# A change to a kernel

A Trainium2 kernel in Tile. Each change is traced through the code before it is run; then its result is given, and at the end why.

## The inputs

From the reference program:

~~~python
D_MODEL = 1024
BATCH = 1
SEQ = 256
DEPTH = 1
MEM_LEN = 256
CHUNK = 64
ML_HEADS = 4
ML_DV = D_MODEL // ML_HEADS
ML_DQK = ML_DV // 2
ML_QK_W = ML_HEADS * ML_DQK
ML_V_W = ML_HEADS * ML_DV
GDN_DK = 128
GDN_DV = 128
GDN_QK_HEADS = D_MODEL // GDN_DK
GDN_V_HEADS = 2 * GDN_QK_HEADS
GDN_QK_W = GDN_QK_HEADS * GDN_DK
GDN_V_W = GDN_V_HEADS * GDN_DV
GDN_CONV_CH = 2 * GDN_QK_W + GDN_V_W
CONV_K = 4
XA_HEADS = 4
XA_DH = D_MODEL // XA_HEADS
N_EXPERTS = 32
TOP_K = 4
D_EXPERT = D_MODEL
SWIGLU_LIMIT = 7.0
SWIGLU_ALPHA = 1.702
MOE_BLOCK = 256
DN_ALPHA = (2 * DEPTH) ** 0.25
DN_BETA = (8 * DEPTH) ** -0.25
LN_EPS = 1e-5
RMS_EPS = 1e-6
IN_SPLITS = (ML_QK_W, ML_QK_W, ML_V_W, ML_V_W, 2 * ML_HEADS,
             GDN_CONV_CH, GDN_V_W, GDN_V_HEADS, GDN_V_HEADS, D_MODEL, D_MODEL)
IN_W = sum(IN_SPLITS)
kernel_name = 'hybrid_mlstm_gdn_xattn_moe_deepnorm'
~~~

The reference program's inputs, by name, type and shape:

~~~text
x: float32 [1, 256, 1024]
mem: float32 [1, 256, 1024]
ln_in_g: float32 [1024]
ln_in_b: float32 [1024]
w_in: float32 [1, 1024, 11304]
ml_gate_bias: float32 [1, 8]
ml_norm_g: float32 [1, 1024]
gdn_conv_w: float32 [1, 4, 4096]
gdn_a_log: float32 [1, 16]
gdn_dt_bias: float32 [1, 16]
gdn_norm_g: float32 [1, 128]
w_branch_ml: float32 [1, 1024, 1024]
w_branch_gdn: float32 [1, 2048, 1024]
w_mix_out: float32 [1, 1024, 1024]
ln1_g: float32 [1, 1024]
ln1_b: float32 [1, 1024]
xa_wq: float32 [1, 1024, 1024]
xa_wk: float32 [1, 1024, 1024]
xa_wv: float32 [1, 1024, 1024]
xa_wo: float32 [1, 1024, 1024]
ln2_g: float32 [1, 1024]
ln2_b: float32 [1, 1024]
w_router: float32 [1, 1024, 32]
b_router: float32 [1, 32]
w_gu: float32 [1, 32, 1024, 2048]
b_gu: float32 [1, 32, 2048]
w_dn: float32 [1, 32, 1024, 1024]
b_dn: float32 [1, 32, 1024]
ln3_g: float32 [1, 1024]
ln3_b: float32 [1, 1024]
~~~

## The kernel

This version passes the check below. Parts that the changes do not touch are left out, as marked.

~~~python
from contextlib import ExitStack
import concourse.bass as bass
import concourse.tile as tile
from concourse import mybir
from concourse._compat import with_exitstack
F32 = mybir.dt.float32
F32R = mybir.dt.float32r
BF16 = mybir.dt.bfloat16
I32 = mybir.dt.int32
U32 = mybir.dt.uint32
AF = mybir.ActivationFunctionType
OP = mybir.AluOpType
AX = mybir.AxisListType
PSUM = bass.MemoryType.PSUM
DRAM = bass.MemoryType.DRAM
S = 256
D = 1024
KT = 8
CH = 64
NCH = S // CH
HQ = 8
HV = 16
MH = 4
NE = 32
CAP = 64
ALPHA = 2.0 ** 0.25
NEG = -1.0e30
RING = 20
GM_AT = []
IY = 6
LN1Y = 1
FA = 10
NXV = 4
FQ = 6
GM_PRE = 3
MQ0, MK0, MV0, MO0, MIF0 = 0, 512, 1024, 2048, 3072
CV0, GZ0, GA0, GM0, GG0 = 3080, 7176, 9224, 9256, 10280
class Block:
    def __init__(self, w2d, r0, c0, x, tm=False, first=True, last=True, evac=None, before=None, after=None):
        self.w2d, self.r0, self.c0, self.x, self.tm = w2d, r0, c0, x, tm
        self.first, self.last, self.evac, self.before, self.after = first, last, evac, before, after
        self.ps, self.half_evac = None, None
@with_exitstack
def tile_layer(ctx: ExitStack, tc: tile.TileContext, A, out, stop=None):
    nc = tc.nc
    x2 = A["x"][0]
    mem2 = A["mem"][0]
    w_in = A["w_in"][0]
    ctx.enter_context(tc.manual_schedule())
    const = ctx.enter_context(tc.tile_pool(name="const", bufs=1))
    keep = ctx.enter_context(tc.tile_pool(name="keep", bufs=1))
    dram = ctx.enter_context(tc.tile_pool(name="dram", bufs=1, space=DRAM))
    pctx = ctx.enter_context(ExitStack())
    psum = pctx.enter_context(tc.tile_pool(name="psum", bufs=1, space=PSUM))
    sm = ctx.enter_context(tc.tile_pool(name="small", bufs=2))
    rctx = ctx.enter_context(ExitStack())
    wpool = rctx.enter_context(tc.tile_pool(name="wpool", bufs=1, side="right"))
    act1 = rctx.enter_context(tc.tile_pool(name="act1", bufs=6, side="right"))
    tmp = rctx.enter_context(tc.tile_pool(name="tmp", bufs=9, side="right"))
    lctx = ctx.enter_context(ExitStack())
    act2 = lctx.enter_context(tc.tile_pool(name="act2", bufs=9))
    mk_pool = lctx.enter_context(tc.tile_pool(name="mix_small", bufs=1))
    def ps_proj(name):
        return psum.tile([128, 512], F32, name=name, tag="pp", bufs=3)
    def ps_misc(name):
        return psum.tile([128, 512], F32, name=name, tag="pt", bufs=5)
    def a1(shape, dt, name):
        return act1.tile(shape, dt, name=name, tag="a1")
    def a2(shape, dt, name):
        return act2.tile(shape, dt, name=name, tag="a2")
    def t2(shape, name, dt=F32):
        return tmp.tile(shape, dt, name=name, tag="t2")
    def bcast_row(dst, ap1d):
        nc.gpsimd.dma_start(dst, bass.AP(tensor=ap1d.tensor, offset=ap1d.offset, ap=[[0, 128], [1, D]]))
    def dump(t):
        nc.sync.dma_start(out[0].rearrange("(t p) d -> p t d", p=128), t)
    blocks = []
    sides = []
    def load(b):
        b.raw = wpool.tile([128, KT, 256], F32, name="w_raw", tag="w_raw", bufs=2)
        for kh in range(2):
            r0 = b.r0 + kh * 512
            nc.sync.dma_start(b.raw[:, 4 * kh:4 * kh + 4],
                              b.w2d[r0:r0 + 512, b.c0:b.c0 + 256].rearrange("(k p) c -> p k c", p=128))
        b.hi, b.lo = [], []
    def split_part(b, c):
        if b.tm:
            shape, raw = [128, 4, 256], b.raw[:, 4 * c:4 * c + 4]
        else:
            shape, raw = [128, KT, 128], b.raw[:, :, c * 128:(c + 1) * 128]
        sp = wpool.tile([128, 2] + shape[1:], F32R, name="w_sp", tag="w_sp", bufs=4)
        hi, lo = sp[:, 0], sp[:, 1]
        nc.scalar.copy(hi, raw)
        nc.vector.tensor_sub(lo, raw, hi)
        b.hi.append(hi)
        b.lo.append(lo)
    def half(b, c):
        xh, xl = b.x
        if b.ps is None:
            if b.last and not b.half_evac:
                b.ps = ps_proj("ps_proj").rearrange("p (c t) -> p c t", c=2)
            else:
                b.ps = [ps_proj("ps_proj0")[:, :256], ps_proj("ps_proj1")[:, :256]]
        cs = slice(c * 128, (c + 1) * 128)
        o = b.ps[c] if isinstance(b.ps, list) else b.ps[:, c]
        for k in range(KT):
            st, sp = b.first and k == 0, b.last and k == KT - 1
            if b.tm:
                wh, wl = b.hi[k // 4][:, k % 4], b.lo[k // 4][:, k % 4]
                nc.tensor.matmul(o, xh[:, k, cs], wh, start=st, stop=False, skip_group_check=True)
                nc.tensor.matmul(o, xh[:, k, cs], wl, start=False, stop=False, skip_group_check=True)
                nc.tensor.matmul(o, xl[:, k, cs], wh, start=False, stop=sp, skip_group_check=True)
            else:
                wh, wl = b.hi[c][:, k], b.lo[c][:, k]
                nc.tensor.matmul(o, wh, xh[:, k], start=st, stop=False, skip_group_check=True)
                nc.tensor.matmul(o, wh, xl[:, k], start=False, stop=False, skip_group_check=True)
                nc.tensor.matmul(o, wl, xh[:, k], start=False, stop=sp, skip_group_check=True)
    def step_sides():
        for g in list(sides):
            try:
                next(g)
            except StopIteration:
                sides.remove(g)
    def drain(g):
        if g in sides:
            for _ in g:
                pass
            sides.remove(g)
    def spawn(g):
        sides.append(g)
        try:
            next(g)
        except StopIteration:
            sides.remove(g)
        return g
    def run_blocks(seq, ahead=()):
        full = list(seq) + list(ahead)
        def get(i):
            return full[i] if i < len(full) else None
        prev = None
        for i, b in enumerate(seq):
            for c in range(2):
                if c == 0:
                    for j in (i, i + 1, i + 2):
                        nb = get(j)
                        if nb is not None and not hasattr(nb, "raw"):
                            load(nb)
                    while len(b.hi) < 2:
                        split_part(b, len(b.hi))
                nb = get(i + 1)
                if nb is not None and len(nb.hi) == c:
                    split_part(nb, c)
                if c == 0 and b.before:
                    b.before()
                if not b.first and c == 0:
                    b.ps = full[i - 1].ps if i else prev_ps
                half(b, c)
                step_sides()
                if c == 0 and prev is not None and prev.last and prev.evac:
                    spawn(prev.evac(prev.ps))
                    prev = None
                if b.half_evac:
                    b.half_evac(b.ps[c], c)
            prev = b
        if prev is not None and prev.evac:
            spawn(prev.evac(prev.ps))
    def evac_now(gen):
        for _ in gen:
            pass
    ident = const.tile([128, 128], F32, name="ident")
    imj = const.tile([128, 128], F32, name="imj")
    nc.gpsimd.iota(imj, pattern=[[1, 128]], base=0, channel_multiplier=-1, allow_small_or_imprecise_dtypes=True)
    nc.vector.tensor_scalar(ident, imj, 0.0, None, op0=OP.is_equal)
    ones = const.tile([128, 128], F32, name="ones")
    nc.vector.memset(ones, 1.0)
    eps_ln = const.tile([128, 1], F32, name="eps_ln")
    nc.vector.memset(eps_ln, 1e-5)
    eps_rms = const.tile([128, 1], F32, name="eps_rms")
# ... lines 179 to 182 left out
    hres = keep.tile([128, 2, D], F32, name="hres")
# ... lines 184 to 186 left out
    def ln_norm(gb, mv, split_t=False):
        sd = sm.tile([128, 2], F32, name="ln_sd")
        nc.scalar.activation(sd, mv[:, :, 1], AF.Sqrt, bias=eps_ln)
        rs = sm.tile([128, 2], F32, name="ln_rs")
        nc.vector.reciprocal(rs, sd)
        for t in range(2):
            nc.vector.scalar_tensor_tensor(hres[:, t], hres[:, t], mv[:, t, 0:1], gb[:, 0], op0=OP.subtract, op1=OP.mult)
            nc.vector.scalar_tensor_tensor(hres[:, t], hres[:, t], rs[:, t:t + 1], gb[:, 1], op0=OP.mult, op1=OP.add)
            yield
    def transpose_split(src, hi, lo):
        for kp in range(KT // 2):
            ps = ps_misc("ps_tr").rearrange("p (k t) -> p k t", k=2)
            for k in range(2):
                for t in range(2):
                    nc.tensor.transpose(ps[:, k, t * 128:(t + 1) * 128],
                                        src[:, t, (2 * kp + k) * 128:(2 * kp + k + 1) * 128], ident)
            nc.scalar.copy(hi[:, 2 * kp:2 * kp + 2], ps)
            nc.vector.tensor_sub(lo[:, 2 * kp:2 * kp + 2], ps, hi[:, 2 * kp:2 * kp + 2])
            yield
    def small_params():
        P = {}
        P["smif"] = mk_pool.tile([128, KT, 8], F32, name="smif")
        P["sgab"] = mk_pool.tile([128, KT, 32], F32, name="sgab")
        nc.gpsimd.dma_start(P["smif"], w_in[:, MIF0:MIF0 + 8].rearrange("(k p) c -> p k c", p=128))
        nc.gpsimd.dma_start(P["sgab"], w_in[:, GA0:GA0 + 32].rearrange("(k p) c -> p k c", p=128))
        rb = P["rb"] = mk_pool.tile([128, 2], F32, name="rb")
        nc.gpsimd.memset(rb, 0.0)
        def col(dst, ap, off, n, step):
            nc.gpsimd.dma_start(dst, bass.AP(tensor=ap.tensor, offset=ap.offset + off, ap=[[step, n], [1, 1]]))
# ... lines 216 to 226 left out
    P = small_params()
# ... lines 228 to 231 left out
    mask128 = mk_pool.tile([128, 128], F32, name="mask128")
    nc.vector.tensor_scalar(mask128, imj, 0.0, NEG, op0=OP.is_lt, op1=OP.mult)
    mask_t = mk_pool.tile([128, CH], F32, name="mask_t")
    mask_n = mk_pool.tile([128, CH], F32, name="mask_n")
# ... lines 236 to 239 left out
    sel_m = mk_pool.tile([MH, MH, 128], F32, name="sel_m")
    nc.vector.tensor_copy(sel_m, ident[:MH, :MH][:, :, None].to_broadcast([MH, MH, 128]))
    sel_p = a2([16, HQ, 2, 64], F32, "sel_p")
    r16 = mk_pool.tile([16, 2, HQ], F32, name="r16")
    nc.vector.tensor_copy(r16, ident[:16, :16].rearrange("r (p h) -> r p h", p=2))
    nc.vector.tensor_copy(sel_p, r16.rearrange("r p h -> r h p")[:, :, :, None].to_broadcast([16, HQ, 2, 64]))
    rst = mk_pool.tile([96, 2, 3, HQ], F32, name="rst")
# ... lines 247 to 249 left out
    sgn = mk_pool.tile([128, 1], F32, name="sgn")
# ... lines 251 to 263 left out
    kT_d = dram.tile([128, KT * S], F32, name="kT_d")
    C = {}
    def gen_ln_in():
        st = sm.tile([128, 2, 2, 6], F32, name="ln_st0")
        mv = sm.tile([128, 2, 2], F32, name="ln_mv0")
        for t in range(2):
            for i in range(2):
                nc.vector.bn_stats(st[:, t, i], hres[:, t, i * 512:(i + 1) * 512])
            nc.vector.bn_aggr(mv[:, t], st[:, t])
        yield
        yield from ln_norm(gb_in, mv)
        yield from transpose_split(hres, hT_hi, hT_lo)
    def ev_xk(u):
        def f(ps):
            nc.scalar.copy(kT_sp[:, 2 * u:2 * u + 2], ps)
            if u == 3:
                nc.gpsimd.dma_start(kT_d, kT_sp.rearrange("p k t -> p (k t)"))
            return
            yield
        return f
    def gen_rows():
        fac = mk_pool.tile([128, 1], F32, name="fac")
        nc.scalar.activation(fac, P["rb"][:, 1:2], AF.Exp)
        nc.vector.tensor_scalar(fac, fac, -1.0, None, op0=OP.mult)
        rb = P["rb"]
        nc.scalar.copy(wsm_hi, wsm)
        nc.vector.tensor_sub(wsm_lo, wsm, wsm_hi)
        pv = ps_misc("ps_vec")
        nc.tensor.transpose(pv[:, 0:128], P["cw_r"], ident)
        nc.tensor.transpose(pv[:, 128:137], P["ng_r"], ident[:9, :9])
        cw = C["cw"] = mk_pool.tile([128, 4, 32], F32, name="cw")
        nc.vector.tensor_copy(cw, pv[:, 0:128].rearrange("p (j t) -> p j t", j=4))
        ng = C["ng"] = mk_pool.tile([128, 9], F32, name="ng")
        nc.vector.tensor_copy(ng, pv[:, 128:137])
        yield
        ps = ps_misc("ps_small")
# ... lines 300 to 303 left out
        stack = C["stack"] = mk_pool.tile([96, S], F32, name="stack")
        nc.vector.memset(stack, 0.0)
        L = slice(64, 112)
        R = a2([128, 8, S], F32, "row_tmp")
# ... lines 308 to 327 left out
        nc.vector.tensor_tensor_scan(cum[L], dmul[L], rows[L], 0.0, op0=OP.mult, op1=OP.add)
        nc.scalar.copy(stack[0:16], cum[96:112])
        nc.vector.tensor_copy(stack[64:80].rearrange("r (c i) -> r c i", i=CH),
                              cum[96:112].rearrange("r (c i) -> r c i", i=CH)[:, :, CH - 1:CH].to_broadcast([16, NCH, CH]))
        nc.scalar.copy(bcum, cum[64:68])
        yield
        yield
# ... lines 335 to 339 left out
        mc = C["mc"] = mk_pool.tile([MH, S], F32, name="mc")
# ... lines 341 to 348 left out
        gcol = C["gcol"] = mk_pool.tile([128, NCH, 3, HQ], F32, name="gcol")
        nc.vector.tensor_copy(gcol, pg)
        edec = C["edec"] = mk_pool.tile([128, NCH, HQ], F32, name="edec")
        nc.vector.tensor_sub(edec, gcol[:, :, 2], gcol[:, :, 0])
        nc.scalar.activation(edec, edec, AF.Exp)
        egam = C["egam"] = mk_pool.tile([128, NCH, HQ], F32, name="egam")
# ... lines 355 to 365 left out
        egt = C["egt"] = mk_pool.tile([128, NCH, HV], F32, name="egt")
        nc.scalar.activation(egt, pe1, AF.Exp)
        mflo = C["mflo"] = mk_pool.tile([128, 2, MH], F32, name="mflo")
        nc.scalar.activation(mflo, pc[:, :, 1], AF.Exp, scale=-1.0)
        mcol = C["mcol"] = mk_pool.tile([128, 2, MH], F32, name="mcol")
        nc.vector.tensor_copy(mcol, pc[:, :, 0])
    def gen_decay():
# ... lines 373 to 390 left out
        for hp in range(2):
            ms = slice(16 * hp, 16 * hp + 16)
            nc.scalar.activation(en2[:, ms], en2[:, ms], AF.Exp)
            nc.scalar.activation(et2[:, ms], et2[:, ms], AF.Exp)
    kq, vP, kdt = [], [], []
    ssk = mk_pool.tile([128, HQ, NCH], F32, name="ssk")
    ssq = mk_pool.tile([128, HQ, NCH], F32, name="ssq")
    b2 = mk_pool.tile([128, NCH, HQ], F32, name="b2")
    begam = mk_pool.tile([128, NCH, HQ], F32, name="begam")
    rbeta = mk_pool.tile([128, NCH, HQ], F32, name="rbeta")
    def conv_taps(ps, ch0):
        cw = C["cw"]
        y = t2([128, 2, S], "cv_y")
        for c in range(2):
            nc.scalar.activation(y[:, c], ps[:, c], AF.Copy, scale=cw[:, 3, ch0 + c:ch0 + c + 1])
        for j in range(1, 4):
            for c in range(2):
                nc.vector.scalar_tensor_tensor(y[:, c, j:], ps[:, c, :S - j], cw[:, 3 - j, ch0 + c:ch0 + c + 1],
                                               y[:, c, j:], op0=OP.mult, op1=OP.add)
        return y
    def ev_k(u, is_q):
        def f(ps):
            if not kq:
                for i in range(2):
                    kq.append(a2([128, 4, NCH, 2, CH], F32, f"kq{i}"))
                    kdt.append(a2([128, 4, NCH, 128], F32, f"kdt{i}"))
            y = conv_taps(ps, 2 * u + (0 if is_q else 8))
            yield
            kd = a1([128, 2, 8, 128], F32, "kdup")
# ... lines 420 to 423 left out
            g, h0 = u // 2, 2 * (u % 2)
            nc.gpsimd.tensor_copy(kq[g][:, h0:h0 + 2, :, int(is_q)].rearrange("p h c i -> p (h c) i"),
                                  dup[:, :, :, 0].rearrange("p h c i -> p (h c) i"))
            sq = kd[:, 1]
# ... lines 428 to 431 left out
            for m in range(8):
                nc.tensor.matmul(p[:, m:m + 1], sq[:, m], ones[:, 0:1], start=True, stop=True)
            nc.vector.tensor_copy((ssq if is_q else ssk)[:, 2 * u:2 * u + 2], p[:, 0:8].rearrange("p (h c) -> p h c", h=2))
            if is_q:
                return
# ... lines 437 to 445 left out
    def gen_kk():
        e_t, e_n, gcol = C["e_t"], C["e_n"], C["gcol"]
        t = sm.tile([128, NCH, HQ], F32, name="b2_t")
# ... lines 449 to 455 left out
        for hh in range(HQ):
            pk = ps_misc("ps_kk").rearrange("p (c w i) -> p c w i", c=NCH, w=2)
            kv = kq[hh // 4][:, hh % 4]
            for c in range(NCH):
                for par in range(2):
# ... lines 461 to 466 left out
    def gen_inv():
        a_n = C["e_n"]
        an2 = a_n.rearrange("p h c j -> p (h c) j")
        a_d = dram.tile([4, 32, 32, 32], F32, name="a_d")
# ... lines 471 to 493 left out
        xt_d = dram.tile([4, 32, 32, 32], F32, name="xt_d")
        x_d = dram.tile([2, 32, 32, 32], F32, name="x_d")
# ... lines 496 to 544 left out
    oss = mk_pool.tile([128, NCH, HQ], F32, name="oss")
    def gen_scan():
# ... lines 547 to 550 left out
        for c in range(NCH):
            V = {}
            def key_state(g):
                gs = slice(4 * g, 4 * g + 4)
                p = ps_misc("ps_ks").rearrange("p (h d) -> p h d", h=4)
                for k in range(4):
                    for par in range(2):
                        nc.tensor.matmul(p[par * 64:par * 64 + 64, k], kq[g][:, k, c, 0], st[:, 4 * g + k, par],
                                         start=True, stop=True)
                t1 = t2([128, 4, 128], "sc_t")
                nc.vector.tensor_mul(t1, p, begam[:, c, gs][:, :, None].to_broadcast([128, 4, 128]))
                nc.vector.tensor_sub(vP[g][:, :, c], vP[g][:, :, c], t1)
            def solve(g):
# ... lines 564 to 569 left out
                V[g] = t2([128, 4, 128], "vn")
                nc.scalar.copy(V[g], p)
                if c:
                    p = ps_misc("ps_qs").rearrange("p (h d) -> p h d", h=4)
                    for k in range(4):
                        for par in range(2):
                            nc.tensor.matmul(p[par * 64:par * 64 + 64, k], kq[g][:, k, c, 1], st[:, 4 * g + k, par],
                                             start=True, stop=True)
                    nc.vector.tensor_mul(vP[g][:, :, c], p, egam[:, c, gs][:, :, None].to_broadcast([128, 4, 128]))
            def update(g):
                gs = slice(4 * g, 4 * g + 4)
                if c + 1 < NCH:
# ... lines 582 to 585 left out
                    for par in range(2):
# ... lines 587 to 590 left out
                        if c:
                            nc.vector.tensor_add(st[:, gs, par], st[:, gs, par], p)
                        else:
                            nc.vector.tensor_copy(st[:, gs, par], p)
            def output(g):
# ... lines 596 to 602 left out
                if c:
                    nc.vector.tensor_add(o, o, p)
                else:
                    nc.vector.tensor_copy(o, p)
                osq = t2([128, 4, 128], "o_sq")
# ... lines 608 to 622 left out
        t = sm.tile([128, NCH, HQ], F32, name="os_t")
# ... lines 624 to 638 left out
    M = {}
    def ev_mqk(u):
        def f(ps):
            if "qk" not in M:
                M["qk"] = a1([128, 2, MH, S], F32, "mqk")
            nc.scalar.activation(M["qk"][:, u // 2, 2 * (u % 2):2 * (u % 2) + 2], ps, AF.Copy,
                                 scale=1.0 if u < 2 else 128.0 ** -0.5)
            return
            yield
        return f
    def ev_mv(u):
        def f(ps):
            if "v" not in M:
                M["v"] = a1([128, 2, MH, 256], F32, "mvt")
            nc.scalar.copy(M["v"][:, :, u], ps)
            return
            yield
        return f
    def gen_mlstm():
        mqk, mvt, mc, mcol, mflo = M["qk"], M["v"], C["mc"], C["mcol"], C["mflo"]
        hm = M["h"] = a1([128, 2, D], F32, "hm")
        v4 = mk_pool.tile([128, 3, MH, 2], F32, name="ml_v")
        E = {}
# ... lines 662 to 675 left out
        def values(hd):
# ... lines 677 to 679 left out
            for t in range(2):
                pj = [e[:, 0:128]] if t == 0 else [e[:, 128:256], e[:, 256:384]]
                for jt, p in enumerate(pj):
                    nc.tensor.matmul(pn[:, t], p, mvt[:, jt, hd], start=jt == 0, stop=jt == t)
# ... lines 684 to 708 left out
    def ev_gm(u):
        def f(ps):
            if "gm" not in M:
                M["gm"] = a1([128, KT, S], F32, "gm")
            nc.scalar.activation(M["gm"][:, 2 * u:2 * u + 2], ps, AF.Sigmoid)
            return
            yield
        return f
    def ev_mo(u):
        def f(ps):
# ... lines 719 to 734 left out
            ks = slice(2 * u, 2 * u + 2)
            nc.scalar.copy(hi[:, ks], sg)
            nc.vector.tensor_sub(lo[:, ks], sg, hi[:, ks])
        return f
    def ev_yml(u):
        def f(ps):
            m = M["gm"][:, 2 * u:2 * u + 2]
            nc.vector.tensor_mul(m, m, ps)
            return
            yield
        return f
    og = []
    def ev_gz(u):
        def f(ps):
            drain(C["scan"])
            if len(og) <= u // 4:
                og.append((a2([128, KT, S], F32R, f"og_hi{u // 4}"), a2([128, KT, S], F32R, f"og_lo{u // 4}")))
            sg = t2([128, 2, S], "gate_s")
            nc.scalar.activation(sg, ps, AF.Silu)
            hi, lo = og[u // 4]
            ks = slice(2 * (u % 4), 2 * (u % 4) + 2)
            nc.vector.tensor_mul(sg, sg, C["oT"][u // 4][:, ks])
            yield
            nc.scalar.copy(hi[:, ks], sg)
            nc.vector.tensor_sub(lo[:, ks], sg, hi[:, ks])
        return f
    gg_s = {}
    mT = []
    def ev_gg(u):
        def f(ps):
            gg_s[u] = t2([128, 2, S], "gg_s")
            nc.scalar.activation(gg_s[u], ps, AF.Sigmoid)
            return
            yield
        return f
    def ev_yg(u):
        def f(ps):
            if not mT:
                mT.extend([a1([128, KT, S], F32R, "mT_hi"), a1([128, KT, S], F32R, "mT_lo")])
            sg = gg_s[u]
            ks = slice(2 * u, 2 * u + 2)
            for c in range(2):
                nc.vector.tensor_mul(sg[:, c], sg[:, c], ps[c])
            nc.vector.tensor_add(sg, sg, M["gm"][:, ks])
            nc.scalar.copy(mT[0][:, ks], sg)
            nc.vector.tensor_sub(mT[1][:, ks], sg, mT[0][:, ks])
            return
            yield
        return f
    LN = {}
    def ev_res(which, u):
        def f(ps, t=slice(0, 2)):
            if which not in LN:
                LN[which] = (sm.tile([128, 2, 4, 6], F32, name=f"ln_st{which}"), sm.tile([128, 2, 4], F32, name=f"ln_mv{which}"))
            cs = slice(u * 256, (u + 1) * 256)
            nc.vector.scalar_tensor_tensor(hres[:, t, cs], hres[:, t, cs], ALPHA, ps, op0=OP.mult, op1=OP.add)
            for i in (range(2) if u < 3 else [t]):
                nc.vector.bn_stats(LN[which][0][:, i, u], hres[:, i, cs])
            return
            yield
        return f
    def ev_norm(which):
        def f(ps, t):
            for _ in ev_res(which, 3)(ps, t):
                pass
            st, mv = LN[which]
            nc.vector.bn_aggr(mv[:, t, 0:2], st[:, t])
            nc.scalar.activation(mv[:, t, 2:3], mv[:, t, 1:2], AF.Sqrt, bias=eps_ln)
            nc.vector.reciprocal(mv[:, t, 3:4], mv[:, t, 2:3])
            nc.vector.tensor_scalar(hres[:, t], hres[:, t], mv[:, t, 0:1], mv[:, t, 3:4], op0=OP.subtract, op1=OP.mult)
        return f
# ... lines 806 to 809 left out
    for u, is_q in ((0, 1), (1, 1), (0, 0), (2, 1), (1, 0), (3, 1), (2, 0), (3, 0)):
        conv.append(Block(w_in, 0, CV0 + (0 if is_q else 1024) + u * 256, xh, evac=ev_k(u, bool(is_q))))
    side_m = ([Block(w_in, 0, MQ0 + u * 256, xh, evac=ev_mqk(u)) for u in range(4)] +
              [Block(w_in, 0, MV0 + u * 256, xh, tm=True, evac=ev_mv(u)) for u in range(4)])
# ... lines 814 to 823 left out
    for u in range(4):
        br.append(Block(w_in, 0, GG0 + u * 256, xh, evac=ev_gg(u)))
        br.append(Block(wbg, 0, u * 256, None, last=False))
        br.append(Block(wbg, 1024, u * 256, None, first=False, evac=ev_yg(u)))
    mix = [Block(A["w_mix_out"][0], 0, u * 256, None, tm=True, evac=ev_res(1, u) if u < 3 else None) for u in range(4)]
    mix[3].half_evac = ev_norm(1)
    load(seq[0])
# ... lines 831 to 838 left out
    drain(g_ln)
    g_rows = spawn(gen_rows())
    conv[0].before = None
    def start_kk():
        def g():
            yield from gen_kk()
            yield from gen_inv()
            while C.get("v_done", 0) < HQ:
                yield
            yield from gen_scan()
        C["scan"] = spawn(g())
    conv[10].before = start_kk
    def start_decay():
        spawn(gen_decay())
    conv[5].before = start_decay
    run_blocks(conv, ph2[:2])
    for g in list(sides):
        if g is not C["scan"]:
            drain(g)
    M["gen"] = spawn(gen_mlstm())
    run_blocks(ph2, yml[:2])
    for g in list(sides):
        if g is not C["scan"]:
            drain(g)
    for b in yml:
        b.x = M["hT"]
    run_blocks(yml, gz[:2])
    run_blocks(gz, br[:2])
    for g in list(sides):
        drain(g)
    for u in range(4):
        br[3 * u + 1].x = og[0]
        br[3 * u + 2].x = og[1]
    run_blocks(br, mix[:2])
    for g in list(sides):
        drain(g)
    for b in mix:
        b.x = mT
    XA = {}
    def gen_mem2():
        mt2 = a1([128, 2, D], F32, "mem_t2")
        nc.gpsimd.dma_start(mt2, mem2.rearrange("(t p) d -> p t d", p=128))
        XA["m_hi"] = a1([128, KT, S], F32R, "memT2_hi")
        XA["m_lo"] = a1([128, KT, S], F32R, "memT2_lo")
        for _ in range(3):
            yield
        yield from transpose_split(mt2, XA["m_hi"], XA["m_lo"])
    g_mem = spawn(gen_mem2())
    xv_b = [Block(A["xa_wv"][0], 0, u * 256, None, tm=True) for u in range(4)]
    xq_b = [Block(A["xa_wq"][0], 0, u * 256, None) for u in range(4)]
    wo_b = [Block(A["xa_wo"][0], 0, u * 256, None, tm=True, evac=ev_res(2, u) if u < 3 else None) for u in range(4)]
    wo_b[3].half_evac = ev_norm(2)
    run_blocks(mix, xv_b[:2])
    drain(g_mem)
    for g in list(sides):
        drain(g)
    for b in xv_b:
        b.x = (XA["m_hi"], XA["m_lo"])
    lctx.close()
    late = ctx.enter_context(tc.tile_pool(name="late", bufs=1, reuse_waits="tile"))
    ring1 = ctx.enter_context(tc.tile_pool(name="ring1", bufs=6, reuse_waits="tile"))
    xctx = ctx.enter_context(ExitStack())
    xa2 = xctx.enter_context(tc.tile_pool(name="xa2", bufs=3, reuse_waits="tile"))
    def ax(shape, dt, name):
        return xa2.tile(shape, dt, name=name, tag="ax")
    W = {"n": 0, "pool2": None, "t": {}}
    def load_expert_tile():
        n = W["n"]
        if n >= NE * 12:
            return
        W["n"] += 1
        e, i = divmod(n, 12)
        r = n if n < RING - 1 else ([0, 1, 2, 3, RING - 1] + list(range(4, RING - 1)))[(n - RING + 1) % RING]
        if r < 6:
            w = ring1.tile([128, 2 * D], F32, name="ew1", tag="ew1")
        elif r < 12:
            w = a1([128, 2 * D], F32, "ew2")
        elif r < 14:
            w = wpool.tile([128, 2 * D], F32, name="ew3", tag="w_raw", bufs=2)
        elif r < 18:
            w = wpool.tile([128, 2 * D], F32, name="ew4", tag="w_sp", bufs=4)
        else:
            w = W["pool2"].tile([128, 2 * D], F32, name="ew5", tag="ew5")
        if i < 8:
            nc.sync.dma_start(w, A["w_gu"][0, e, i * 128:(i + 1) * 128, :])
        else:
            k = i - 8
            nc.sync.dma_start(w.rearrange("p (k c) -> p k c", k=2),
                              A["w_dn"][0, e, k * 256:(k + 1) * 256, :].rearrange("(k p) c -> p k c", p=128))
        W["t"][e, i] = w
    gbr = late.tile([32, 128], F32, name="gbr")
    for i, nm in enumerate(("ln1_g", "ln1_b", "ln2_g", "ln2_b")):
        nc.gpsimd.dma_start(gbr[8 * i:8 * i + 8], A[nm].rearrange("o (k p) -> (o k) p", p=128))
    gbc = late.tile([128, 32], F32, name="gbc")
    wr = late.tile([128, KT, NE], F32, name="wr")
    nc.gpsimd.dma_start(wr, A["w_router"][0].rearrange("(k p) e -> p k e", p=128))
    br = late.tile([1, NE], F32, name="br")
    nc.gpsimd.dma_start(br, A["b_router"])
    bgu = late.tile([128, 512], F32, name="bgu")
    for g in range(4):
        nc.gpsimd.dma_start(bgu[g * 32:(g + 1) * 32], A["b_gu"][0, :, g * 512:(g + 1) * 512])
    bdn = late.tile([128, 512], F32, name="bdn")
    for g in range(2):
        nc.gpsimd.dma_start(bdn[g * 64:g * 64 + 32], A["b_dn"][0, :, g * 512:(g + 1) * 512])
        nc.gpsimd.dma_start(bdn[g * 64 + 32:g * 64 + 33], A["ln2_b"][:, g * 512:(g + 1) * 512])
    io32 = late.tile([128, NE], F32, name="io32")
    nc.gpsimd.iota(io32, pattern=[[1, NE]], base=0, channel_multiplier=0, allow_small_or_imprecise_dtypes=True)
    io64 = late.tile([128, CAP], F32, name="io64")
    nc.gpsimd.iota(io64, pattern=[[1, CAP]], base=1, channel_multiplier=0, allow_small_or_imprecise_dtypes=True)
    tri = late.tile([128, 128], BF16, name="tri")
    nc.vector.tensor_scalar(tri, imj, 0.0, None, op0=OP.is_gt)
    ones_b = late.tile([128, 128], BF16, name="ones_b")
    nc.vector.memset(ones_b, 1.0)
    def affine_col(dst, src, k, on_act, c0=16):
        g, b = gbc[:, c0 + k:c0 + k + 1], gbc[:, c0 + 8 + k:c0 + 9 + k]
        if on_act:
            nc.scalar.activation(dst, src, AF.Identity, bias=b, scale=g)
        else:
            nc.vector.tensor_scalar(dst, src, g, b, op0=OP.mult, op1=OP.add)
    def gen_ln1():
        pg2 = ps_misc("ps_g2")
        nc.tensor.transpose(pg2[:, :32], gbr, ident[:32, :32])
        nc.vector.tensor_copy(gbc, pg2[:, :32])
        hi = XA["h_hi"] = a1([128, KT, S], F32R, "h1T_hi")
        lo = XA["h_lo"] = a1([128, KT, S], F32R, "h1T_lo")
        for _ in range(LN1Y):
            yield
        for kp in range(KT // 2):
            ps = ps_misc("ps_tr").rearrange("p (k t) -> p k t", k=2)
            for t in range(2):
                for k in range(2):
                    nc.tensor.transpose(ps[:, k, t * 128:(t + 1) * 128],
                                        hres[:, t, (2 * kp + k) * 128:(2 * kp + k + 1) * 128], ident)
            h = t2([128, 2, S], "h1T")
            for k in range(2):
                affine_col(h[:, k], ps[:, k], 2 * kp + k, bool(k), 0)
            nc.scalar.copy(hi[:, 2 * kp:2 * kp + 2], h)
            nc.vector.tensor_sub(lo[:, 2 * kp:2 * kp + 2], h, hi[:, 2 * kp:2 * kp + 2])
            yield
        kT = XA["kT"] = a1([128, KT, S], F32, "kT")
        nc.gpsimd.dma_start(kT.rearrange("p k t -> p (k t)"), kT_d)
        gb1 = ax([128, 2, D], F32, "ln1_gb")
        bcast_row(gb1[:, 0], A["ln1_g"])
        bcast_row(gb1[:, 1], A["ln1_b"])
        for _ in range(6):
# ... lines 984 to 989 left out
    RT = {}
    def gen_router():
        wrg = RT["w"] = late.tile([128, KT, NE], F32, name="wrg")
# ... lines 993 to 997 left out
        rb = RT["b"] = late.tile([1, NE], F32, name="rbias")
# ... lines 999 to 1005 left out
    def ev_xv(u):
        def f(ps):
            if "v" not in XA:
                XA["v"] = a1([128, 2, D], F32, "xv")
            nc.scalar.copy(XA["v"][:, :, u * 256:(u + 1) * 256], ps)
            return
            yield
        return f
    def attention(hd, q):
# ... lines 1015 to 1019 left out
        v4 = sm.tile([128, 2, 4], F32, name="x_v")
# ... lines 1021 to 1035 left out
        pT = t2([128, 2, S], "x_pT")
        nc.scalar.copy(pT, ppt)
        yield
        po = ps_misc("ps_xo").rearrange("p (d t) -> p d t", d=2)
# ... lines 1040 to 1043 left out
        ks = slice(2 * hd, 2 * hd + 2)
        nc.scalar.copy(XA["o"][0][:, ks], po)
        nc.vector.tensor_sub(XA["o"][1][:, ks], po, XA["o"][0][:, ks])
    def ev_xq(u):
        def f(ps):
            q = t2([128, 2, S], "x_q")
            nc.scalar.activation(q, ps, AF.Copy, scale=1.0 / 16.0)
            yield
            yield from attention(u, q)
        return f
    for u in range(4):
        xv_b[u].evac = ev_xv(u)
        xq_b[u].evac = ev_xq(u)
    def fetch(to):
        def f():
            if W["n"] < to:
                load_expert_tile()
        return f
    def fetch_all(to):
        def f():
            while W["n"] < to:
                load_expert_tile()
        return f
    for b in xv_b + xq_b:
        b.before = fetch(6)
    xq_b[2].before = fetch(FQ + 1)
    xq_b[3].before = fetch_all(FQ + 2)
    wo_b[0].before = fetch_all(FA)
    wo_b[1].before = fetch_all(12)
    g_ln1 = spawn(gen_ln1())
    run_blocks(xv_b[:NXV], xq_b[:2])
    while "kT" not in XA:
        next(g_ln1)
    for b in xq_b:
        b.x = (XA["h_hi"], XA["h_lo"])
    run_blocks(xq_b, (xv_b[NXV:] + wo_b)[:2])
    if NXV < 4:
        run_blocks(xv_b[NXV:], wo_b[:2])
    for g in list(sides):
        drain(g)
    for b in wo_b:
        b.x = XA["o"]
    g_rt = spawn(gen_router())
    fetch_all(6)()
    if stop == "h1":
        dump(hres)
        return
    run_blocks(wo_b)
    fetch_all(RING - 2)()
    xctx.close()
    moe = ctx.enter_context(tc.tile_pool(name="moe", bufs=1, reuse_waits="tile"))
    W["pool2"] = ctx.enter_context(tc.tile_pool(name="ring4", bufs=2, reuse_waits="tile"))
    zT = W["pool2"].tile([128, KT, S], F32, name="zT", tag="ew5")
    fetch_all(RING - 1)()
    def m2(shape, name, dt=F32):
        return tmp.tile(shape, dt, name=name, tag="t2")
    z = hres
    drain(g_rt)
    pctx.close()
    psum = ctx.enter_context(tc.tile_pool(name="psum2", bufs=1, space=PSUM, reuse_waits="tile"))
    pacc = [[psum.tile([128, 512], F32, name=f"pacc{t}{n}") for n in range(2)] for t in range(2)]
    def ps_x(name):
        return psum.tile([128, 512], F32, name=name, tag="px", bufs=2)
    def ps_gu(name):
        return psum.tile([128, 512], F32, name=name, tag="pgu", bufs=2)
    top = moe.tile([128, 2, 8], F32, name="top")
    tix = moe.tile([128, 2, 8], U32, name="tix")
    tif = moe.tile([128, 2, 8], F32, name="tif")
    oh4 = moe.tile([128, 2, 4, NE], F32, name="oh4")
    rtb = moe.tile([128, 2, NE], BF16, name="rtb")
    lg = []
    for t in range(2):
        ts = slice(t * 128, (t + 1) * 128)
        for kq in range(2):
            ps = ps_gu("ps_zT").rearrange("p (k t) -> p k t", k=4)
            for k in range(4):
                kk = 4 * kq + k
                nc.tensor.transpose(ps[:, k], z[:, t, kk * 128:(kk + 1) * 128], ident)
            (nc.scalar.copy if kq else nc.vector.tensor_copy)(zT[:, 4 * kq:4 * kq + 4, ts], ps)
        lg.append(ps_x("ps_lg")[:, :NE])
        nc.tensor.matmul(lg[t], ones[0:1, :], RT["b"], start=True, stop=False)
        for k in range(KT):
            nc.tensor.matmul(lg[t], zT[:, k, ts], RT["w"][:, k], start=False, stop=k == KT - 1)
    for t in range(2):
        nc.vector.max(top[:, t], lg[t])
        nc.vector.max_index(tix[:, t], top[:, t], lg[t])
        nc.vector.tensor_copy(tif[:, t], tix[:, t])
        nc.vector.tensor_tensor(oh4[:, t], io32[:, None, :].to_broadcast([128, 4, NE]),
                                tif[:, t, 0:4][:, :, None].to_broadcast([128, 4, NE]), op=OP.is_equal)
        with nc.allow_low_precision("counts of 0 and 1"):
            nc.vector.tensor_reduce(rtb[:, t], oh4[:, t].rearrange("p k e -> p e k"), axis=AX.X, op=OP.add)
    pp = ps_x("ps_pos")[:, :3 * NE].rearrange("p (t e) -> p t e", t=3)
    nc.tensor.matmul(pp[:, 0], tri, rtb[:, 0], start=True, stop=True)
    nc.tensor.matmul(pp[:, 1], ones_b, rtb[:, 0], start=True, stop=False)
    nc.tensor.matmul(pp[:, 1], tri, rtb[:, 1], start=False, stop=True)
    nc.tensor.matmul(pp[:, 2], ones_b, rtb[:, 0], start=True, stop=False)
    nc.tensor.matmul(pp[:, 2], ones_b, rtb[:, 1], start=False, stop=True)
    pos = moe.tile([128, 2, NE], F32, name="pos")
    nc.vector.scalar_tensor_tensor(pos, pp[:, 0:2], 1.0, rtb, op0=OP.add, op1=OP.mult)
    EB = 2
    XG = {}
    def gather(b):
        oh = moe.tile([128, 2, EB, CAP], F32, name="oh")
        for t in range(2):
            nc.vector.tensor_tensor(oh[:, t], io64[:, None, :].to_broadcast([128, EB, CAP]),
                                    pos[:, t, b * EB:(b + 1) * EB][:, :, None].to_broadcast([128, EB, CAP]),
                                    op=OP.is_equal)
        xg = moe.tile([128, KT, EB, CAP], F32, name="xg")
        for kp in range(2):
            ps = ps_x("ps_xg").rearrange("p (k e) -> p k e", k=4)
            for k in range(4):
                kk = 4 * kp + k
                for t in range(2):
                    nc.tensor.matmul(ps[:, k], z[:, t, kk * 128:(kk + 1) * 128],
                                     oh[:, t].rearrange("p e s -> p (e s)"), start=t == 0, stop=t == 1)
            for k in range(4):
                affine_col(xg[:, 4 * kp + k].rearrange("p e s -> p (e s)"), ps[:, k], 4 * kp + k, bool(k % 2))
        XG[b] = (oh, xg)
    cnt = moe.tile([128, NE], F32, name="cnt")
    nc.vector.tensor_copy(cnt, pp[:, 2])
    gather(0)
    w4 = moe.tile([128, 2, 4], F32, name="w4")
    wsum = moe.tile([128, 2, 2], F32, name="wsum")
    nc.vector.tensor_tensor(w4, top[:, :, 0:4], top[:, :, 0:1].to_broadcast([128, 2, 4]), op=OP.subtract)
    nc.scalar.activation(w4, w4, AF.Exp)
    nc.vector.tensor_reduce(wsum[:, :, 0], w4, axis=AX.X, op=OP.add)
    nc.vector.reciprocal(wsum[:, :, 1], wsum[:, :, 0])
    nc.vector.tensor_mul(w4, w4, wsum[:, :, 1:2].to_broadcast([128, 2, 4]))
    for t in range(2):
        nc.vector.tensor_mul(oh4[:, t], oh4[:, t], w4[:, t][:, :, None].to_broadcast([128, 4, NE]))
    gate = moe.tile([128, 2, NE], F32, name="gate")
    nc.vector.tensor_reduce(gate, oh4.rearrange("p t k e -> p t e k"), axis=AX.X, op=OP.add)
    ov = moe.tile([128, NE], F32, name="ov")
    nc.vector.tensor_scalar(ov, cnt, float(CAP), None, op0=OP.is_gt)
    zr32 = moe.tile([128, NE], F32, name="zr32")
    nc.vector.memset(zr32, 0.0)
    rank = moe.tile([128, NE], F32, name="rank")
    nc.vector.tensor_tensor_scan(rank, zr32, ov, 0.0, op0=OP.add, op1=OP.add)
    nov = moe.tile([1, 1], I32, name="nov")
    nc.vector.tensor_copy(nov, rank[0:1, NE - 1:NE])
    gov = moe.tile([128, 2, NE], F32, name="gov")
    nc.vector.scalar_tensor_tensor(gov, pos, float(CAP), gate, op0=OP.is_gt, op1=OP.mult)
    def gates_transposed():
        pgt = ps_x("ps_gT")
        gT = m2([128, S], "gT")
        g2 = m2([128, 2, 2, 64], "g2")
        nc.vector.memset(g2, ALPHA)
        nc.vector.tensor_copy(g2[:, :, :, 0:NE], gate[:, :, None, :].to_broadcast([128, 2, 2, NE]))
        for t in range(2):
            nc.tensor.transpose(pgt[:, t * 128:(t + 1) * 128], g2[:, t].rearrange("p a e -> p (a e)"), ident)
        nc.vector.tensor_copy(gT, pgt[:, :S])
        return gT
    def start_sum(gT):
        for t in range(2):
            for n in range(2):
                q = slice(n * 64, n * 64 + 33)
                nc.tensor.matmul(pacc[t][n], gT[q, t * 128:(t + 1) * 128], bdn[q], start=True, stop=False,
                                 skip_group_check=True)
                for k in range(4):
                    nc.tensor.matmul(pacc[t][n][:, k * 128:(k + 1) * 128], zT[:, 4 * n + k, t * 128:(t + 1) * 128],
                                     RT["dg"][n][:, k], start=False, stop=False, skip_group_check=True)
    def swiglu(pg, pu):
        g = m2([128, 512], "sw_g")
        nc.vector.tensor_scalar(g, pg, 7.0, None, op0=OP.min)
        sg = m2([128, 512], "sw_s")
        nc.scalar.activation(sg, g, AF.Sigmoid, scale=1.702)
        u = m2([128, 512], "sw_u")
        nc.vector.tensor_scalar(u, pu, 7.0, -7.0, op0=OP.min, op1=OP.max)
        nc.vector.scalar_tensor_tensor(g, u, 1.0, g, op0=OP.add, op1=OP.mult)
        nc.vector.tensor_mul(g, g, sg)
        return g
    def combine(e, ct, y):
        for t in range(2):
            for n in range(2):
                q = slice(n * 64, n * 64 + 64)
                nc.tensor.matmul(pacc[t][n], ct[q, t * 128:(t + 1) * 128], y[q], start=False, stop=e == NE - 1,
                                 skip_group_check=True)
    st3 = moe.tile([128, 2, 2, 6], F32, name="ln_st3")
    mv3 = moe.tile([128, 2, 2], F32, name="ln_mv3")
    sd3 = moe.tile([128, 2], F32, name="ln_sd3")
    def ln3_stats():
        for t in range(2):
            for n in range(2):
                nc.vector.bn_stats(st3[:, t, n], pacc[t][n])
            nc.vector.bn_aggr(mv3[:, t], st3[:, t])
        nc.scalar.activation(sd3, mv3[:, :, 1], AF.Sqrt, bias=eps_ln)
        nc.vector.reciprocal(sd3, sd3)
    def overflow(ovt, brow, ovw):
        hT, aT = ovt[:, 0], ovt[:, 1]
        cur = moe.tile([128, 1], F32, name="cur")
        nc.vector.memset(cur, 1.0)
        sel = moe.tile([128, NE], F32, name="ov_sel")
        gc = moe.tile([128, 4], F32, name="ov_gc")
        scr = moe.tile([128, NE], F32, name="ov_scr")
        eid = moe.tile([1, 1], I32, name="ov_eid")
        n_ov = nc.values_load(nov[0:1, 0:1], min_val=0, max_val=NE)
        with tc.For_i(0, n_ov, 1):
# ... lines 1241 to 1250 left out
            for t in range(2):
# ... lines 1252 to 1257 left out
                for j in range(2):
# ... lines 1259 to 1272 left out
                    for b in range(4):
                        nc.tensor.transpose(pa[:, b * 128:(b + 1) * 128], a[:, b * 128:(b + 1) * 128], ident)
                    nc.scalar.copy(aT[:, 4 * j:4 * j + 4].rearrange("p b s -> p (b s)"), pa)
                py = [ps_gu("ov_y0"), ps_gu("ov_y1")]
                for k in range(KT):
# ... lines 1278 to 1282 left out
                for n in range(2):
                    ysb = m2([128, 512], "ov_ys")
                    nc.scalar.activation(ysb, py[n], AF.Copy, scale=gc[:, t:t + 1])
                    nc.vector.tensor_add(pacc[t][n], pacc[t][n], ysb)
            ln3_stats()
    pend = None
    def expert(e):
        nonlocal pend
        oh, xg = XG[e // EB]
        ei = e % EB
        wt = W["t"]
        og = m2([128, 2, 2, CAP], "ohg")
        for t in range(2):
            nc.vector.tensor_scalar(og[:, t], oh[:, t, ei:ei + 1].to_broadcast([128, 2, CAP]),
                                    gate[:, t, e:e + 1], None, op0=OP.mult)
        pg = ps_gu("ps_g")
        pu = ps_gu("ps_u")
        for i, w in enumerate((pg, pu)):
            for n in range(2):
                g = 2 * i + n
                nc.tensor.matmul(w[n * 64:n * 64 + 64],
                                 ident[g * 32:(g + 1) * 32, g * 32 + e:g * 32 + e + 1].to_broadcast([NE, CAP]),
                                 bgu[g * 32:(g + 1) * 32], start=True, stop=False,
                                 tile_position=(g * 32, n * 64))
        for k in range(KT):
            for w, c0 in ((pg, 0), (pu, D)):
                for n in range(2):
                    nc.tensor.matmul(w[n * 64:n * 64 + 64], xg[:, k, ei], wt[e, k][:, c0 + n * 512:c0 + (n + 1) * 512],
                                     start=False, stop=k == KT - 1)
            if e == 0 and k == 4:
                gT = gates_transposed()
            if e == NE - 1 and k in (1, 3, 4, 5):
                i, n = divmod((1, 3, 4, 5).index(k), 2)
                pb = ps_x("ps_gb")
                nc.tensor.matmul(pb, ones[0:1, :], rows3[:, i * D + n * 512:i * D + (n + 1) * 512], start=True, stop=True)
                nc.scalar.copy(gb3[:, i, n * 512:(n + 1) * 512], pb)
            if e == NE - 1 and k == 2:
                combine(*pend)
                pend = None
        a = swiglu(pg, pu)
        if pend:
            combine(*pend)
        elif e == 0:
            start_sum(gT)
        if ei == EB - 1 and e + 1 < NE:
            gather(e // EB + 1)
        pa = ps_x("ps_aT")
        for b in range(4):
            nc.tensor.transpose(pa[:, b * 128:(b + 1) * 128], a[:, b * 128:(b + 1) * 128], ident)
        aT = m2([128, 4, 2, CAP], "aT")
        nc.scalar.copy(aT.rearrange("p b n s -> p (b n s)"), pa)
        pc = ps_x("ps_ct")
        for t in range(2):
            nc.tensor.transpose(pc[:, t * 128:(t + 1) * 128], og[:, t].rearrange("p a s -> p (a s)"), ident)
        ct = m2([128, S], "ct")
        nc.vector.tensor_copy(ct, pc[:, :S])
        py = ps_x("ps_y")
        for k in range(KT):
            wd = wt[e, 8 + k // 2].rearrange("p (k c) -> p k c", k=2)[:, k % 2]
            for n in range(2):
                nc.tensor.matmul(py[n * 64:n * 64 + 64], aT[:, k % 4, k // 4], wd[:, n * 512:(n + 1) * 512],
                                 start=k == 0, stop=k == KT - 1)
        y = m2([128, 512], "y")
        nc.scalar.copy(y, py)
        pend = (e, ct, y)
    for e in range(NE):
        while W["n"] < min(NE * 12, 12 * (e + 1) + RING - (e == 0)):
            load_expert_tile()
        if e == NE - 1:
            rows3 = ring1.tile([128, 2 * D], F32, name="ln3_rows", tag="ew1")[0:1]
            nc.gpsimd.dma_start(rows3[:, 0:D], A["ln3_g"])
            nc.gpsimd.dma_start(rows3[:, D:2 * D], A["ln3_b"])
            gb3 = ring1.tile([128, 2, D], F32, name="ln3_gb", tag="ew1")
            yo = a1([128, 2, D], F32, "yo")
            ovt = a1([128, 2, KT, 128], F32, "ov_t")
            brow = a1([128, 2 * D], F32, "ov_b")[0:1]
            ovw = [a1([128, 2 * D], F32, "ov_w") for _ in range(2)]
        expert(e)
    combine(*pend)
    ln3_stats()
    overflow(ovt, brow, ovw)
    for t in range(2):
        for n in range(2):
            ns = slice(n * 512, (n + 1) * 512)
            nc.vector.scalar_tensor_tensor(yo[:, t, ns], pacc[t][n], mv3[:, t, 0:1], gb3[:, 0, ns], op0=OP.subtract, op1=OP.mult)
            nc.vector.scalar_tensor_tensor(yo[:, t, ns], yo[:, t, ns], sd3[:, t:t + 1], gb3[:, 1, ns], op0=OP.mult, op1=OP.add)
        nc.sync.dma_start(out[0, t * 128:(t + 1) * 128], yo[:, t])
_INS = ['x', 'mem', 'ln_in_g', 'ln_in_b', 'w_in', 'ml_gate_bias', 'ml_norm_g', 'gdn_conv_w', 'gdn_a_log',
        'gdn_dt_bias', 'gdn_norm_g', 'w_branch_ml', 'w_branch_gdn', 'w_mix_out', 'ln1_g', 'ln1_b',
        'xa_wq', 'xa_wk', 'xa_wv', 'xa_wo', 'ln2_g', 'ln2_b', 'w_router', 'b_router', 'w_gu', 'b_gu',
        'w_dn', 'b_dn', 'ln3_g', 'ln3_b']
def kernel(**inputs):
    import numpy as _np
    import concourse.bacc as _bacc
    import concourse.tile as _tile
    from concourse import mybir as _mybir
    from concourse.bass_utils import run_bass_kernel_spmd as _run
    nc = _bacc.Bacc("TRN2", target_bir_lowering=False, num_devices=1)
    arrays, aps = {}, {}
    for name in _INS:
        a = _np.ascontiguousarray(inputs[name])
        arrays[f"in_{name}_dram"] = a
        aps[name] = nc.dram_tensor(f"in_{name}_dram", a.shape, _mybir.dt.from_np(a.dtype), kind="ExternalInput").ap()
    out = nc.dram_tensor("out_0_dram", (1, S, D), _mybir.dt.from_np(_np.dtype("float32")), kind="ExternalOutput").ap()
    with _tile.TileContext(nc) as tc:
        tile_layer(tc, aps, out)
    r = _run(nc, [arrays], core_ids=[0])
    return r.results[0]["out_0_dram"]
~~~

## The check

Each version is built for the chip and then run in the instruction-level simulator with its race detector on. The run must end, and the outputs must be finite and agree with the reference within bounds. A version can fail by a data race, a semaphore race, a deadlock, NaN or inf, wrong values, a read of memory that it has not written, or a refusal by the build. The simulator fills memory that was never written with NaN and refuses most reads of bytes that still belong to an earlier tile. Tile gives a tile its slot at its first write; tiles of one tag take their slots in the order in which the code first writes them, while other ready work may be reordered; a deadlock over slots is found when the kernel is built.

## Change 1, to the kernel above

~~~diff
--- before.py
+++ after.py
@@ -29,9 +29,9 @@
 GM_AT = []
 IY = 6
 LN1Y = 1
-FA = 10
-NXV = 4
-FQ = 6
+FA = 8
+NXV = 3
+FQ = 4
 GM_PRE = 3
 MQ0, MK0, MV0, MO0, MIF0 = 0, 512, 1024, 2048, 3072
 CV0, GZ0, GA0, GM0, GG0 = 3080, 7176, 9224, 9256, 10280
@@ -908,7 +908,7 @@
             return
         W["n"] += 1
         e, i = divmod(n, 12)
-        r = n if n < RING - 1 else ([0, 1, 2, 3, RING - 1] + list(range(4, RING - 1)))[(n - RING + 1) % RING]
+        r = n if n < RING - 1 else (list(range(8)) + [RING - 1] + list(range(8, RING - 1)))[(n - RING + 1) % RING]
         if r < 6:
             w = ring1.tile([128, 2 * D], F32, name="ew1", tag="ew1")
         elif r < 12:
@@ -1119,7 +1119,7 @@
             for k in range(4):
                 kk = 4 * kq + k
                 nc.tensor.transpose(ps[:, k], z[:, t, kk * 128:(kk + 1) * 128], ident)
-            (nc.scalar.copy if kq else nc.vector.tensor_copy)(zT[:, 4 * kq:4 * kq + 4, ts], ps)
+            (nc.vector.tensor_copy if t and kq else nc.scalar.copy)(zT[:, 4 * kq:4 * kq + 4, ts], ps)
         lg.append(ps_x("ps_lg")[:, :NE])
         nc.tensor.matmul(lg[t], ones[0:1, :], RT["b"], start=True, stop=False)
         for k in range(KT):
~~~

### Trace

1. The diff, hunk by hunk.
 - Constants: `FA` 10→8, `NXV` 4→3, `FQ` 6→4. They set how many expert tiles are loaded before given blocks, and where the fourth `xv` block runs.
 - `load_expert_tile`: the permutation for n ≥ 19 becomes `[0..7, 19, 8..18]`; it touches tags `ew1`, `a1`, `w_raw`, `w_sp`, `ew5`.
 - zT copies: ScalarE now takes (t0,kq0), (t0,kq1), (t1,kq0); VectorE takes (t1,kq1). PSUM tag `pgu`, destination `zT`.

2. Fetch counts. `xv_b + xq_b` get `fetch(6)`, one tile per block while n < 6. Then `xq_b[2].before = fetch(5)` and `xq_b[3].before = fetch_all(6)`. Order with NXV=3: xv0, xv1, xv2 give n=3; xq0, xq1 give 4, 5; xq2 asks `W["n"] < 5`, false; xq3 fills to 6; xv3 has `fetch(6)`, nothing. Tiles 0..5 have r<6, all in `ring1`, 6 bufs. `fetch_all(6)()` is then a no-op. wo0 fetches to 8 (tiles 6, 7 in `a1`), wo1 to 12 (tiles 8..11), then `fetch_all(18)` gives 12, 13 in `w_raw` and 14..17 in `w_sp`, and `fetch_all(19)` gives tile 18 in `ew5`.

3. Does an `a1` tile loaded at wo0 wait for something issued later? The tag has 6 slots. Tiles printed in this phase are `memT2_hi`, `memT2_lo`, `h1T_hi`, `h1T_lo`, `kT`, `xv`, and `XA["o"]` in partly unseen code. At wo0 tiles 6, 7 take slots that earlier tiles of the tag release. Formerly wo0 asked for four tiles, now two, so demand is later, never earlier. wo1 reaches the same 12. This closes on the smaller count.

4. NXV=3: does moving xv3 after xq break readers? `run_blocks(xv_b[:3], xq_b[:2])` loads ahead xq0, xq1. `run_blocks(xq_b, (xv_b[3:] + wo_b)[:2])` looks ahead to xv3, wo0. `run_blocks(xv_b[3:], wo_b[:2])` runs under `if NXV < 4`. Each block is loaded once because of `hasattr(nb, "raw")`, and in run order. wo0 has split parts when its run starts.
 `xv_b` uses x = memT2, so memT2 lives through xq. `a1` then holds m_hi, m_lo, h_hi, h_lo, kT, xv: six. `XA["o"]` needs two more `a1`-sized tiles if it comes from that tag; its allocation is in left-out lines.

5. Who reads XA["v"]? `ev_xv(u)` writes columns u*256..; head width is 256, so head hd reads column block hd. Attention for head 3 is spawned as the evac of xq3. In `run_blocks(xq_b, ...)` the last evac is spawned at the very end: `spawn(prev.evac(prev.ps))`, whose first `next` runs to the yield after the `q` copy, before `attention` begins. Then the xv3 run: half 0, `step_sides()` advances attention(3) once; half 1, step again; then `spawn(ev_xv(3))` writes columns 768..1023. Attention for head 3 thus takes two steps before the write is traced.
 Does it read v within two steps? After the first `next`, step one runs lines 1015 to the first yield. The printed segment puts `nc.scalar.copy(pT, ppt)`, then `yield`, then `po`, which holds the v product. Lines 1021 to 1035 are partly unseen, and hold scores, softmax and transposes. If they contain at least one yield, the yield after pT is reached at the second step, and `po` runs at the third, after ev_xv(3) in `drain`. With no yield there, step one stops after pT, and step two would read v before it is written. The deciding lines are left out.

6. That sequence is what `NXV < 4` exists for: the printed code already contains that branch and `xv_b[NXV:]` lookahead. Softmax between the matmul of scores and the transpose is a natural place for yields, but it is not shown.

7. Does `XA["o"]` deadlock? If its two tiles come from `a1`, they take the 7th and 8th places and must wait for slots of that tag to be released. `memT2_hi` and `memT2_lo` are released only after xv3's matmuls. `nc.scalar.copy(XA["o"][0][:, ks], po)` for head 0 is traced during the xq run, ahead of xv3 in PE order.
 Blocking chain: ScalarE in order waits for the slot; PE's xv3 matmuls need `split_part` by ScalarE of xv3. xv3's splits are traced at `nb = get(i + 1)` during xq3, after head 0's output (spawned in xq1, several steps on). Under `manual_schedule` ScalarE order follows the code, so waiting for those two would be a cycle.
 Is `mem_t2` counted? It is released earlier. The count of other holders: hm, gm, mT are finished before. `ax` has bufs 3 of the same role: `ln1_gb` takes one, two remain. `ax` is otherwise unused in print, so o_hi and o_lo fit exactly the remaining two of bufs=3.

8. Step 7 therefore closes on `xa2` bufs=3, as far as printed; `xctx.close()` after `run_blocks(wo_b)` agrees, since o is last read by wo.

9. Ring permutation. Once all slots of a tag are held, its next tile must wait for a release in that tag. For n=19..: r = 0..7 (ew1 six, a1 two), 19 (`ew5`), 8..11 (`a1`), 12, 13, 14..17, 18 (`ew5`). `ew5` has bufs 2: zT first, tile 18 second, n=27 (r=19) reuses zT's slot, n=38 tile 18's.
 zT's last reader is `start_sum(gT)` in `expert(0)`. Before expert(0) W["n"] goes to min(384, 12+20−1)=31, so n=27 is loaded then and its DMA waits for zT. Tiles 19..26 wait for tiles 0..7, read by expert 0's gate/up loop; n=28..30 (r=8,9,10) wait for tiles 8..10, the down weights read after start_sum in expert 0. Expert 0 needs only tiles 0..11, all loaded earlier, so SP stalls without a cycle. Formerly n=23 waited for zT; now tiles 4..7 go first, in consumption order.
 Later: expert 1 loads to 44, needing 12..23, and n=31..43 wait on tiles 11..23, all available. Last: ew1 tiles at e=31 follow all loads.

10. zT copies: ScalarE reads PSUM, writes SBUF fp32; legal. Each `ps_zT` bank has one reader; matmuls on `zT` get their waits from tracked dependencies. VectorE `max` on lg follows.

11. Weighing. No certain fault. The riskiest new access is head 3's read of v's columns 768..1023 after ev_xv(3); the printed yields leave room, and the existing `NXV < 4` branch fits it. If it fails, an unwritten read or a slot cycle is likeliest. The forecast is a pass.

Verdict before the run: it passes the check (chance of passing: 77 in 100).

### Result

The version deadlocked.

~~~text
DeadlockException: Deadlock detected!
Tile ln3_gb_10567 (needed by I-10592, InstTensorCopy from kernel.py::1318) is waiting for a slot of tag 'ew1' of pool 'ring1' (bufs=6); all of that tag's slots are held by ew1_10356, ew1_10472, ew1_10474, ew1_10476, ew1_10478, ln3_rows_10564.
Tile ps_gb_10612 (needed by I-10613, InstMatmult from kernel.py::1317) is waiting for a slot of tag 'px' of pool 'psum2' (bufs=2); all of that tag's slots are held by ps_gb_10590, ps_gb_10605.
If the tiles on a line above must be live at the same time, raise bufs= for their tag or give some of them another tag.
  line 1387, in kernel: with _tile.TileContext(nc) as tc:
~~~

## Trying a fix

`ln3_gb` wants an `ew1` slot, but `ring1` has six: five weight tiles and `ln3_rows` hold them. With the new list in `load_expert_tile`, expert 31's tiles 372..378 get r = 12..18 and 379..383 get r = 0..4, all `ew1`; before, tile 383 had r = 19, tag `ew5`. At k == 1 the copy into `gb3` comes before the last reads of `rows3` and before tiles 379..383 are read, and PE cannot reach those reads: it stops at the third `ps_gb`, since both `px` slots are held by `ps_gb` tiles whose copies into `gb3` are blocked; so no slot frees. The `ps_gb` wait on `px` follows from those blocked copies and closes the cycle. A repair must house `gb3` elsewhere while keeping the new list. Tag `ew5` has two slots and the same tile size: its last weights are 367 (expert 30, i = 7), finished by then, and 378. `gb3` can take 367's slot.

~~~diff
--- before.py
+++ after.py
@@ -1353,5 +1353,5 @@
             nc.gpsimd.dma_start(rows3[:, 0:D], A["ln3_g"])
             nc.gpsimd.dma_start(rows3[:, D:2 * D], A["ln3_b"])
-            gb3 = ring1.tile([128, 2, D], F32, name="ln3_gb", tag="ew1")
+            gb3 = W["pool2"].tile([128, 2, D], F32, name="ln3_gb", tag="ew5")
             yo = a1([128, 2, D], F32, "yo")
             ovt = a1([128, 2, KT, 128], F32, "ov_t")
~~~

`ew1` then ends with tiles 379..383 and `ln3_rows`, exactly six. `ew5` ends with tile 378 and `ln3_gb`, exactly two, and nothing is loaded there later. Both tags hold 8 KiB per partition, so no space is added. Slot allocation had reached expert 31, so earlier deadlocks look unlikely. The remaining risk is a fault hidden by the build's stop, chiefly head 3 reading `XA["v"]` before `ev_xv(3)` writes it, which rests on left-out yields; that weighs lightly. Chance of passing: 88 in 100.

The patched version passed the check.

The run confirms that `gb3` in `ew5` ends the deadlock and that no hidden fault shows in the check; the patched version was not run on a chip. The patch cures the fault and keeps every line of the change, each tested only together with the others. It moves one tile and gives up nothing visible. By the printed lines the `a1` tag would serve too: expert 31's weights use none of it, and five of six slots are borrowed. That was not run. The try's "A repair must house `gb3` elsewhere" is too strict: with `ln3_rows` in that `a1` slot instead, `gb3` could take the `ew1` slot of n = 364, finished in expert 30. That was not run either.

The forecast's worry about left-out yields was a guess; the pass does not bear it out.

## Why change 1 failed

A slot is handed on only after its holder's last use, and a tile asks for it at its first write. Here that write, `nc.scalar.copy(gb3[:, i, ...], pb)`, sits inside expert 31's own loop, ahead of every release in its tag.

Before the change only four of expert 31's weights used that tag, so `ln3_gb` took the slot of n = 365, already finished in expert 30.

On a chip. The build stops while the instructions are being ordered, so no program exists and nothing reaches a chip.

The trace in hindsight. Step 9 went wrong at its close: "Last: ew1 tiles at e=31 follow all loads." Coming after the last load is not enough. It did not ask which `ew1` tiles are still unread when `gb3` is first written. It ran the permutation up to n = 43 and left out the last trips, although the printed list and `if e == NE - 1 and k in (1, 3, 4, 5)` settle both. Step 11's "No certain fault" is false for the same reason.

Step 9 also says "zT first, tile 18 second". Tile 18's DMA, in `fetch_all(RING - 1)()`, is written in the code before the copies into `zT`, so by the first-write rule tile 18 takes its slot first. The conclusion about n = 27 still holds, since `zT` is released in expert 0 and tile 18 only in expert 1.

Step 3 says "Formerly wo0 asked for four tiles, now two". Formerly `xq_b[3].before = fetch_all(FQ + 2)` had already reached 8, so wo0's `fetch_all(10)` also asked for two, tiles 8 and 9. Its conclusion that the demand is later, never earlier, still holds.

Step 5 left its deciding lines open. The patched version keeps `NXV = 3` and passed, with no unwritten read reported.

To carry over. When a change reorders which ring tag each weight tile takes, carry the order to the final tiles and count the slots left for other tiles that borrow the same tag. Compare when those slots are released with the borrowed tile's first write.
